# A change to a kernel

A Trainium2 kernel in raw Bass. Each change is traced through the code before it is run; then its result is given, and at the end why.

## The inputs

From the reference program:

~~~python
D_MODEL = 1024
BATCH = 1
SEQ = 512
DEPTH = 2
DEC_BATCH = 8
DEC_SEQ = 8
PAST_LEN = 2048
PAGE_SIZE = 128
N_A = DEPTH // 2
N_B = DEPTH - N_A
MEM_W = D_MODEL // 4
H_MEM = 4
MEM_HD = MEM_W // H_MEM
N_MEM = 256
RET_HD = 128
H_RET = (D_MODEL - MEM_W) // RET_HD
RET_W = H_RET * RET_HD
RET_CHUNK = 128
V_HD = 128
H_MLA = (D_MODEL - MEM_W) // V_HD
MLA_W = H_MLA * V_HD
Q_LORA = 384
KV_LORA = 256
NOPE = 128
ROPE = 64
Q_BLOCK = 128
D_FF = 4 * D_MODEL
ROPE_BASE = 10000.0
EPS = 1e-6
kernel_name = 'yoco_retention_mla_memory_decoder_step'
F32 = jnp.float32
~~~

The reference program's inputs, by name, type and shape:

~~~text
x_prompt: float32 [1, 512, 1024]
x_sample: float32 [8, 8, 1024]
mem_prompt: float32 [1, 256, 1024]
state_ret: float32 [1, 8, 6, 128, 128]
cache_mla: float32 [160, 128, 320]
cache_mem_k: float32 [2, 8, 256, 4, 64]
cache_mem_v: float32 [2, 8, 256, 4, 64]
page_table: int32 [8, 16]
a_norm1: float32 [1, 1024]
a_w_in: float32 [1, 1024, 3328]
a_w_out: float32 [1, 1024, 1024]
b_norm1: float32 [1, 1024]
b_w_in: float32 [1, 1024, 640]
b_q_norm: float32 [1, 384]
b_w_qb: float32 [1, 384, 1152]
b_w_out: float32 [1, 1024, 1024]
kv_norm: float32 [1024]
w_dkv: float32 [1024, 320]
kv_a_norm: float32 [256]
w_uk: float32 [6, 256, 128]
w_uv: float32 [6, 256, 128]
mem_norm: float32 [2, 1024]
w_mem_k: float32 [2, 1024, 256]
w_mem_v: float32 [2, 1024, 256]
mlp_norm: float32 [2, 1024]
w_up: float32 [2, 1024, 4096]
w_down: float32 [2, 4096, 1024]
final_norm: float32 [1024]
~~~

## The kernel

This version passes the check below. Parts that the changes do not touch are left out, as marked.

~~~python
from contextlib import ExitStack
import numpy as np
import concourse.bass as bass
from concourse import mybir
F32 = mybir.dt.float32
F32R = mybir.dt.float32r
I32 = mybir.dt.int32
ALU = mybir.AluOpType
ACT = mybir.ActivationFunctionType
AX = mybir.AxisListType.X
P = 128
D = 1024
KD = D // P
SEQ, NB, TS = 512, 8, 8
NS = NB * TS
ROWS = SEQ + NS
HALF = ROWS // 2
RT = SEQ // P
# ... lines 19 to 21 left out
H_MLA, Q_LORA, KV, NOPE, ROPE = 6, 384, 256, 128, 64
# ... lines 23 to 32 left out
MEM_UNITS = 2 * RT
# ... lines 34 to 39 left out
GROUP = 8
NGROUP = D_FF // (GROUP * P)
NEW = NS
CHUNK = 512
M_Q = 0
M_Z0 = M_Q + 2
M_MEM = M_Z0 + 4
M_Z = M_MEM + 4 * DEPTH - (M_MEM - M_Q)
M_OUT = [0, 0]
M_MLP = [0, 0]
M_OUT[0] = M_Z + 2 + 4 * H_RET
M_MLP[0] = M_OUT[0] + KD
# ... lines 52 to 54 left out
M_OUT[1] = M_QB + H_MLA + H_MLA // 2
M_MLP[1] = M_OUT[1] + KD
# ... lines 57 to 60 left out
LAP = 2 * GROUP
# ... lines 62 to 97 left out
def freed(n):
    return n - plain(max(0, min(n, M_OUT[1]) - M_QB))
X_BANK = [4, 6, 2, 4, 6, 4, 6, 4]
X_AFTER = {3: 0, 4: 1, 5: 3, 6: 4, 7: 5}
def m_z(h, part):
    return M_Z0 + part if h == 0 else M_Z + 2 + 4 * h + part
class Count:
# ... lines 105 to 111 left out
    def value(self):
        return self.n if self.i is None else self.i * self.lap + self.n
def at(pos, i, lap=LAP):
    return pos if i is None else i * lap + pos
def halves(ap):
    return ap.rearrange("p (a b) -> p a b", a=2)
def build(nc, t, o):
    with ExitStack() as ctx:
# ... lines 120 to 154 left out
        xsrow = take("xsrow", [NS, D])
        memrow = take("memrow", [P, 2, D])
# ... lines 157 to 190 left out
        qr = takeB("qr", [P, H_MLA // 2, ROWS])
# ... lines 192 to 244 left out
        ps = ctx.enter_context(nc.psum_tensor("ps", [P, 8, 512], F32))
# ... lines 246 to 248 left out
        mem_in, gain_in = sem("mem_in"), sem("gain_in")
        x_in = [sem(f"x_in{r}") for r in range(RT + 1)]
# ... lines 251 to 255 left out
        res_act = sem("res_act")
        memT_ready, memT_taken = sem("memT_ready"), sem("memT_taken")
        diag_ready, scale_taken = sem("diag_ready"), sem("scale_taken")
        x_hi, x_lo = sem("x_hi"), sem("x_lo")
# ... lines 260 to 282 left out
        qa_hi, qa_lo, qr_ready = sem("qa_hi"), sem("qa_lo"), sem("qr_ready")
# ... lines 284 to 299 left out
        for n in range(CHUNKS + 2):
            if n < CHUNKS:
                t_order += [("keys", n, u) for u in range(3)]
            if n % 4 == 1 and n < CHUNKS:
                t_order.append(("new", n // 4, 0))
            if n < CHUNKS:
                t_order += [("keys", n, u) for u in (3, 4)]
# ... lines 307 to 312 left out
        def t_done(what):
            kind, n, u = what
            if kind == "keys":
                return (l_keys_dve, n + 1) if u == 3 else (l_keys_act, 4 * n + min(u, 3) + 1)
            return {"new": l_new, "probs": l_probs, "back": l_back}[kind], n + 1
        def pair(b):
            return ps[:, b:b + 2, :].rearrange("p a b -> p (a b)")[:, 0:ROWS]
        def wcols(w, col, k=KD):
            return w[0:k * P, col:col + P].rearrange("(k p) n -> p k n", p=P)
        @block.sync
        def _(sp):
            def load(m, src, i=None, k=KD):
                if m >= NRAW or i is not None:
                    sp.wait_ge(wlo_ready, at(m - NRAW + 1, i))
                sp.dma_start(raw[:, m % NRAW, 0:k, :], src).then_inc(w_loaded[m % NRAW], 16)
# ... lines 328 to 336 stand in the diff
                        load(M_MEM + 4 * layer + 2 * which + j, wcols(w[layer], P * j))
            for h in range(1, H_RET):
                for part in range(4):
                    load(m_z(h, part), wcols(wa, RET_W * part + P * h))
            def out_and_mlp(layer, w_out):
                for j in range(KD):
                    load(M_OUT[layer] + j, wcols(w_out, P * j))
                m0 = M_MLP[layer]
                up, down = t["w_up"][layer], t["w_down"][layer]
                with sp.Fori(0, NGROUP) as i:
                    for j in range(GROUP):
                        load(m0 + j, up[:, bass.ds(i * (GROUP * P) + j * P, P)].rearrange("(k p) n -> p k n", p=P), i)
                    for j in range(KD):
                        load(m0 + GROUP + j, down[bass.ds(i * (GROUP * P), GROUP * P), P * j:P * j + P].rearrange("(k p) n -> p k n", p=P), i)
# ... lines 351 to 354 left out
            sp.wait_ge(wlo_ready, m - NRAW + 1)
            kr_w = t["w_dkv"][:, KV:CKR].rearrange("(k p) n -> p k n", p=P)
            for n in range(2):
                sp.dma_start(raw[:, m % NRAW, :, 64 * n:64 * n + 64], kr_w).then_inc(w_loaded[m % NRAW], 16)
            for j in range(5):
                load(M_BIN + j, wcols(t["b_w_in"][0], P * j))
            sp.wait_ge(acc_ready, M_KV + 3)
            sp.dma_start(table[:, :], t["page_table"].rearrange("(a b) n -> a (b n)", a=1)).then_inc(table_in, 16)
            sp.wait_ge(table_in, 16)
            def load_pages(n):
                for bb in range(2):
                    for g in range(4):
                        e = (2 * (n // 4) + bb) * NPAGES + 4 * (n % 4) + g
                        page = sp.value_load(table[0:1, e:e + 1], min_val=0, max_val=t["cache_mla"].shape[0] - 1)
                        sp.dma_start(pages[SLOT[n]][bb][:, g, :],
# ... lines 370 to 372 left out
            for n, j in enumerate(QB):
# ... lines 374 to 377 left out
                sp.wait_ge(wlo_ready, m - NRAW + 1)
                for a in range(2):
                    c = (NOPE + ROPE) * (2 * (j - H_MLA) + a) + NOPE
                    sp.dma_start(raw[:, m % NRAW, 0:3, 64 * a:64 * a + 64],
                                 wq[:, c:c + 64].rearrange("(k p) n -> p k n", p=P)).then_inc(w_loaded[m % NRAW], 16)
            sp.wait_ge(acc_ready, M_OUT[1])
            sp.wait_ge(wlo_ready, M_OUT[1])
            for n in range(1, CHUNKS):
                before = [x for x in range(n) if SLOT[x] == SLOT[n]]
                if before:
                    sp.wait_ge(l_pv, chunk_step(before[-1]) + 1)
                elif SLOT[n] == 4:
                    sp.wait_ge(out_dma, 16 * (2 * DEPTH + 2))
                    sp.wait_ge(u_sc, MEM_UNITS)
                load_pages(n)
            sp.wait_ge(l_pv, chunk_step(12) + 1)
            out_and_mlp(1, t["b_w_out"][0])
            for n in range(RT + 1):
                sp.wait_ge(y_row_dve, n + 1)
                dst = o["y_p"][0, P * n:P * n + P, :] if n < RT else o["y_s"].rearrange("b t d -> (b t) d")
                sp.dma_start(dst[:, 0:512], yrow[n][0:P if n < RT else NS, 0:512]).then_inc(y_out, 16)
            sp.wait_ge(y_out, 16 * (RT + 1))
            sp.wait_ge(y_out_act, 16 * (RT + 1))
# ... lines 401 to 406 left out
        def k_tiles(m):
            return 3 if M_QB <= m < M_OUT[1] else KD
        @block.gpsimd
        def _(pool):
# ... lines 411 to 413 left out
            pool.wait_ge(x_in[RT], 16)
            for dst, name in ((ropeC, "c_ropeC"), (ropeS, "c_ropeS")):
                pool.dma_start(dst[:, :], t[name]).then_inc(consts_in, 16)
            def sample_memory(layer):
                m = mem[layer]
                def keys(b):
                    if b >= 4:
                        pool.wait_ge(ms_tr, NB * layer + b - 3)
                    pool.dma_start(m["kc"][:, b % 4], t["cache_mem_k"][layer, b].rearrange("(r p) h d -> p r (h d)", p=P)).then_inc(ms_kc[b % 4], 16)
# ... lines 423 to 426 left out
                for b in range(4):
                    keys(b)
                for b in range(4):
                    values(b)
                for b in range(4, NB):
                    keys(b)
# ... lines 433 to 473 left out
        def _(pe):
            mm = pe.matmul
            def dense(m, hi, lo, n=HALF, i=None, ready=None, k=None, part=None, half=None, final=None):
                k = k or k_tiles(m)
                part = part or range(k)
                final = k - 1 if final is None else final
                if 0 in part and half != 1:
                    pe.wait_ge(wlo_ready, at(m + 1, i))
                    n_qb = m - 2 - M_QB
                    if i is None and 0 <= n_qb < len(QB) and QB[n_qb] < H_MLA:
                        pe.wait_ge(q_free, plain(n_qb + 1))
                    elif m >= 2 or i is not None:
                        pe.wait_ge(acc_free, at(freed(m - 1), i))
                s = m % NSPLIT
                cols = ((0, 0),) if n != HALF else ((0, 0), (1, HALF)) if half is None else ((half, HALF * half),)
                for kk in part:
                    if ready is not None:
# ... lines 491 to 496 left out
                    last.then_inc(left_ready if half == 0 else acc_ready, 1)
            def tiles(a):
                return lambda kk, col, n: a[:, kk, col:col + n]
            def stats(squares):
                pe.wait_ge(sq_used, squares)
                for c in range(2):
                    last = mm(ps[:, 4 + c, 0:HALF], ones[:, :], ss[:, HALF * c:HALF * c + HALF], start=True, stop=True)
                last.then_inc(ss_ps, 1)
            def warm(turns, bank):
                for _ in range(turns):
                    pe.transpose(ps[:, bank, 0:P], ident[:, :], ident[:, :])
            def x_turn(kk):
                b = X_BANK[kk]
                if kk in X_AFTER:
                    pe.wait_ge(x_lo, X_AFTER[kk] + 1)
                for r in range(RT + 1):
                    if kk == 0:
                        pe.wait_ge(x_in[r], 16)
                    if r < RT:
                        last = pe.transpose(ps[:, b, P * r:P * r + P], xrow[:, r, P * kk:P * kk + P], ident[:, :])
                    else:
                        last = pe.transpose(ps[:, b + 1, 0:NS], xsrow[:, P * kk:P * kk + P], ident[0:NS, 0:NS])
                last.then_inc(xT_ready, 1)
            def query_step(j, kk):
                if j and kk == 0:
                    pe.wait_ge(x_lo, 3)
                dense(M_Q + j, tiles(xh), tiles(xl), ready=(x_lo, lambda kk: kk + 1), part=range(kk, kk + 1))
            def row_scales():
                pe.wait_ge(diag_ready, 1)
                pe.wait_ge(gain_in, 16 * 3)
                pe.wait_ge(x_lo, 7)
                for r in range(RT):
                    mm(ps[:, 6, P * r:P * r + P], ones[:, :], t1[:, P * r:P * r + P], start=True, stop=True)
                mm(ps[:, 7, 0:NS], ones[0:NS, :], t1[0:NS, SEQ:ROWS], start=True, stop=True).then_inc(ss_ps, 1)
            def memory_turn(n):
                if n == 0:
                    pe.wait_ge(mem_in, 16 * 2)
                    pe.wait_ge(x_lo, KD)
                elif n == 2:
                    pe.wait_ge(scale_taken, 1)
                for kk in range(2):
                    for r in range(2):
                        last = pe.transpose(ps[:, 4 + n, 256 * kk + P * r:256 * kk + P * r + P],
                                            memrow[:, r, P * (2 * n + kk):P * (2 * n + kk) + P], ident[:, :])
                last.then_inc(memT_ready, 1)
            def memory_scales():
                pe.wait_ge(diag_ready, 2)
# ... lines 544 to 683 left out
            def z_tile(h, part, middle=None, u=None):
                for ks in (range(KD // 2), range(KD // 2, KD // 2 + 1), range(KD // 2 + 1, KD)):
                    dense(m_z(h, part), tiles(xh), tiles(xl), part=ks)
                    if middle and 0 in ks:
                        middle(h - 1)
                    if u is not None and KD // 2 in ks:
                        unit_half_a(u)
            def row_scales_between(h):
                row_scales()
            def scales_between(h):
                memory_scales()
            def keys_between(first):
                def middle(h):
                    sample_keys(0, first)
# ... lines 698 to 704 stand in the diff
            x_turn(3)
            query_step(0, 0)
            x_turn(4)
            query_step(0, 1)
            query_step(0, 2)
            query_step(1, 0)
            query_step(1, 1)
            x_turn(5)
            query_step(0, 3)
            query_step(1, 2)
            x_turn(6)
            query_step(1, 3)
# ... lines 717 to 759 left out
            for h in range(1, H_RET):
                for part in range(4):
                    u = unit_of(h, part)
                    def middle(h):
# ... lines 764 to 766 left out
                        if u is not None:
# ... lines 768 to 770 left out
                        if u is not None and part == 0:
# ... lines 772 to 774 left out
                    if u is not None and part % 2:
                        unit_values_a(u)
            def out_part(j, *part):
                dense(M_OUT[0] + j, tiles(mh), tiles(ml), part=part, final=H_RET - 1)
            last = H_RET - 1
            pe.wait_ge(me_lo, MEM_UNITS)
            warm(14, 7)
# ... lines 782 to 792 left out
            warm(24, 7)
            ret_back(last)
            warm(16, 7)
# ... lines 796 to 798 left out
            def out_and_mlp(layer):
                if layer == 1:
                    pe.wait_ge(uv_lo, 1)
                    for j in range(2):
                        dense(M_OUT[1] + j, tiles(mh), tiles(ml), half=1)
                for j in range(2, KD):
                    dense(M_OUT[layer] + j, tiles(mh), tiles(ml))
                x0 = (8, 24)[layer]
                m0, h0 = M_MLP[layer], GROUP * NGROUP * layer
                def group(g):
                    base = LAP * g
                    for j in range(GROUP):
                        if j == 0 and g == 0:
                            dense(m0, tiles(xh), tiles(xl), ready=(x_lo, lambda kk: x0 + kk + 1), part=range(KD - 2))
                            stats((8, 29)[layer])
                            dense(m0, tiles(xh), tiles(xl), ready=(x_lo, lambda kk: x0 + kk + 1), part=range(KD - 2, KD))
                        else:
                            dense(m0 + base + j, tiles(xh), tiles(xl))
                    for j in range(KD - 1):
                        dense(m0 + base + GROUP + j, tiles(mh), tiles(ml),
                              ready=(h_lo, lambda kk: h0 + GROUP * g + kk + 1) if j == 0 else None)
                    for half in range(2):
                        dense(m0 + base + LAP - 1, tiles(mh), tiles(ml), half=half)
# ... lines 822 to 838 left out
            def qb_tile(n):
                if n < M_OUT[1] - M_QB:
                    dense(M_QB + n, tiles(xh), tiles(xl), ready=(qa_lo, lambda kk: kk + 1) if n == 0 else None)
            sample_keys(1, 0)
            sample_keys(1, 1)
            qb_tile(0)
            sample_keys(1, 2)
            sample_keys(1, 3)
            qb_tile(1)
            qb_tile(2)
            sample_scores(1, 0)
            qb_tile(3)
            sample_keys(1, 4)
            sample_keys(1, 5)
            qb_tile(4)
# ... lines 854 to 856 left out
            qb_tile(5)
            sample_values(1, 0)
            sample_scores(1, 1)
            qb_tile(6)
            sample_back(1, 0)
            qb_tile(7)
            sample_turn(1, 1)
            qb_tile(8)
# ... lines 865 to 883 left out
            pe.wait_ge(acc_free, freed(M_OUT[1]))
            pe.wait_ge(q_free, H_MLA)
            pe.wait_ge(qr_ready, H_MLA // 2)
# ... lines 887 to 899 left out
            def turned(kind, n, u=0):
# ... lines 901 to 906 left out
                if kind == "keys":
# ... lines 908 to 926 left out
            for k in range(ITEMS):
# ... lines 928 to 930 left out
                if k >= TURNS:
                    if k == TURNS:
                        pe.wait_ge(uk_T, H_MLA)
                    turned("keys", 0, k - TURNS)
# ... lines 935 to 942 left out
            turned("keys", 0, 3)
# ... lines 944 to 952 left out
            def unit_scores(q):
# ... lines 954 to 961 left out
                else:
                    i, h = (q - MEM_UNITS) // H_MLA, (q - MEM_UNITS) % H_MLA
                    keys = P * (i + 1)
                    mm(ps[:, q % 2, 0:keys], qn[:, h, P * i:P * i + P], kn[:, h, 0:keys], start=True, stop=False)
                    last = mm(ps[:, q % 2, 0:keys], qr[:, h // 2, P * i:P * i + P], krz[:, h % 2, 0:keys], start=False, stop=True)
# ... lines 967 to 1049 left out
            def next_keys(n, u):
                if n > 0:
                    turned("keys", n, u)
            for n in range(-1, CHUNKS + 2):
# ... lines 1054 to 1068 left out
                turned("keys", n, 4)
# ... lines 1070 to 1077 left out
            dense(M_OUT[1], tiles(mh), tiles(ml), half=0)
            turned("back", PAIRS - 1)
            dense(M_OUT[1] + 1, tiles(mh), tiles(ml), half=0)
# ... lines 1081 to 1107 left out
        def _(act):
# ... lines 1109 to 1113 left out
            C = {s: Count(s) for s in (whi_ready, q_free, x_hi, sq_ready, h_hi, std_ready, mem_hi, kv_rows, gate_tanh, me_exp, me_pt,
                                       me_hi, ms_kT, ms_exp, ms_pt, ms_hi, r_act, r_std, r_hi, qa_hi, res_act, memT_taken, acc_free,
                                       kv_act, u_exp, u_pt, u_hi, l_keys_act, l_new, l_exp, l_alpha, uv_hi, y_ready, y_rms, y_row_act, y_sq)}
            f = act.activation
            def w_head(m, i=None):
                act.wait_ge(w_loaded[m % NRAW], at(loaded_value[m], i, 16 * LAP // NRAW))
                if m >= 2 or i is not None:
                    act.wait_ge(acc_ready, at(m - 1, i))
                k = k_tiles(m)
                do(f(wh[:, m % 2, 0:k, :], raw[:, m % NRAW, 0:k, :], ACT.Copy), C[whi_ready])
            def squares(src, n=ROWS):
                if C[sq_ready].n:
                    act.wait_ge(sq_used, C[sq_ready].n)
                do(f(sq[:, 0:n], src, ACT.Square), C[sq_ready])
            def root_table():
                do(f(vec[:, 60:61], vec[:, 60:61], ACT.Sqrt))
            def root(nth, width, out, n=HALF):
                root_table()
                act.wait_ge(ss_ps, nth)
                if n == HALF:
                    do(f(halves(out), ps[:, 4:6, 0:HALF], ACT.Sqrt, bias=EPS, scale=1.0 / width), C[std_ready])
                else:
# ... lines 1136 to 1148 stand in the diff
                do(f(scratch[0:rows, :], src, ACT.Square, accum_out=vec[0:rows, 48 + r:49 + r]))
            def x_head(kk):
                act.wait_ge(xT_ready, kk + 1)
                head(xh[:, kk, :], pair(X_BANK[kk]), G_A1 + kk, C[x_hi])
            def x_keep(kk):
                do(f(res[:, kk, :], pair(X_BANK[kk]), ACT.Copy), C[res_act])
            def row_roots():
                do(f(vec[0:NS, 48 + RT:49 + RT], vec[0:NS, 48 + RT:49 + RT], ACT.Sqrt, bias=EPS, scale=1.0 / D))
                do(f(vec[:, 48:48 + RT], vec[:, 48:48 + RT], ACT.Sqrt, bias=EPS, scale=1.0 / D), C[std_ready])
            def memory_squares(r):
                act.wait_ge(mem_in, 16 * 2)
                do(f(scratch[:, :], memrow[:, r, :], ACT.Square, accum_out=vec[:, 54 + r:55 + r]))
# ... lines 1161 to 1165 left out
            def query_tile(j):
                act.wait_ge(acc_ready, M_Q + j + 1)
                do(f(halves(qm[:, j, :]), acc(M_Q + j), ACT.Copy), C[acc_free])
# ... lines 1169 to 1200 left out
            def sample_heads(layer, g):
                act.wait_ge(ms_otr, 2 * layer + g + 1)
                for a in range(2):
                    for j in range(2):
                        src = ps[64 * a:64 * a + 64, 7, P * j:P * j + P].rearrange("p (b h t) -> p b h t", b=4, h=H_MEM)[:, :, 2 * j + a, :]
                        dst = mh[64 * a:64 * a + 64, 6 + j, SEQ + 32 * g:SEQ + 32 * g + 32].rearrange("p (b t) -> p b t", b=4)
                        do(f(dst, src, ACT.Copy), C[ms_hi])
# ... lines 1208 to 1214 left out
            def ret_back(h):
                act.wait_ge(r_mix, h + 1)
                do(f(mh[:, h, :], onorm[:, :, :].rearrange("p n e -> p (n e)")[:, 0:ROWS], ACT.Copy), C[r_hi])
            def gate(h):
                act.wait_ge(acc_free, freed(m_z(h, 3) + 1))
                do(f(t2[:, :], t1[:, :], ACT.Tanh, scale=0.5), C[gate_tanh])
            def z_tile(h, part, middle=None):
                w_head(m_z(h, part) + 1)
                if middle:
                    middle(h - 1)
                if part == 3:
                    gate(h)
# ... lines 1227 to 1235 stand in the diff
            x_head(3)
            x_head(4)
            x_keep(4)
            x_squares(0)
            x_head(5)
            x_squares(1)
            x_head(6)
            x_keep(6)
            x_head(7)
            x_squares(2)
            x_squares(3)
            x_squares(RT)
            row_roots()
            w_head(M_Z0)
# ... lines 1250 to 1254 left out
            w_head(M_Z0 + 1)
# ... lines 1256 to 1263 left out
            w_head(M_Z0 + 2)
# ... lines 1265 to 1267 left out
            w_head(M_Z0 + 3)
# ... lines 1269 to 1274 left out
            w_head(M_MEM)
# ... lines 1276 to 1285 left out
            w_head(M_MEM + 1)
# ... lines 1287 to 1290 left out
            w_head(M_MEM + 2)
            w_head(M_MEM + 3)
            sample_heads(0, 0)
            sample_exp(0, 1)
            w_head(M_MEM + 4)
            sample_turn(0, 1)
            w_head(M_MEM + 5)
            w_head(M_MEM + 6)
            w_head(M_MEM + 7)
            sample_heads(0, 1)
            kv_to_rows(0)
            kv_to_rows(1)
            w_head(m_z(1, 0))
            kv_to_rows(2)
            kv_to_rows(3)
            for h in range(1, H_RET):
                for part in range(4):
                    u = unit_of(h, part)
                    def middle(h):
# ... lines 1310 to 1313 left out
                        if u is not None:
# ... lines 1315 to 1320 left out
                    if u is not None and part % 2:
                        unit_values_a(u)
            last = H_RET - 1
            w_head(M_OUT[0] + 1)
            ret_rows(last)
            root_table()
            ret_out(last)
            ret_back(last)
            def out_and_mlp(layer, g_next):
                for j in range(KD):
                    w_head(M_OUT[layer] + j + 2)
                    act.wait_ge(acc_free, freed(M_OUT[layer] + j + 1))
                    squares(res[:, j, :])
                    head(xh[:, j, :], res[:, j, :], G_MLP + 8 * layer + j, C[x_hi])
                m0 = M_MLP[layer]
                root((3, 7)[layer], D, rstd[:, :])
# ... lines 1337 to 1346 stand in the diff
                            for c in range(2):
                                part = slice(HALF * c, HALF * c + HALF)
                                act.wait_ge(y_res, c + 1)
                                if c == 0:
                                    act.wait_ge(sq_used, C[sq_ready].n)
                                do(f(sq[:, part], res[:, j, part], ACT.Square), C[y_sq])
                                do(f(ytmp[:, j, part], res[:, j, part], ACT.Copy, scale=gain[:, G_FIN + j:G_FIN + j + 1]), C[y_ready])
                        elif last:
                            act.wait_ge(acc_free, freed(m + 1))
                            squares(res[:, j, :])
                            if g_next is not None:
                                head(xh[:, j, :], res[:, j, :], g_next + j, C[x_hi])
                            else:
                                do(f(ytmp[:, j, :], res[:, j, :], ACT.Copy, scale=gain[:, G_FIN + j:G_FIN + j + 1]), C[y_ready])
                        if m + 2 < M_END:
                            w_head(m + 2, i)
# ... lines 1363 to 1371 left out
            for m in range(M_KV, M_QB):
                for kk in range(3 * (m - M_KV), min(3 * (m - M_KV) + 3, KD)):
                    head(mh[:, kk, :], res[:, kk, :], G_B1 + kk, C[mem_hi])
                w_head(m + 2)
# ... lines 1376 to 1388 left out
            def qb_tile(n):
                m, j = M_QB + n, QB[n]
                if n == 0:
                    for c in range(2):
                        act.dma_start(uk[:, c, :, :], t["w_uk"][:, P * c:P * c + P, :].rearrange("h p n -> p h n")).then_inc(uk_in, 16)
                    act.wait_ge(qa_lo, 3)
                    for c in range(2):
                        act.dma_start(uv[:, c, :, :], t["w_uv"][:, P * c:P * c + P, :].rearrange("h p n -> p h n")).then_inc(uv_in, 16)
                if m + 2 < M_OUT[1]:
                    w_head(m + 2)
                if j < H_MLA:
                    act.wait_ge(acc_ready, m + 1)
                    do(f(halves(qn[:, j, :]), acc(m), ACT.Copy), C[q_free])
            sample_keys(1, 0)
            sample_keys(1, 1)
            qb_tile(0)
            sample_keys(1, 2)
            sample_keys(1, 3)
            qb_tile(1)
            qb_tile(2)
            qb_tile(3)
            sample_exp(1, 0)
            sample_keys(1, 4)
            sample_keys(1, 5)
            qb_tile(4)
            sample_turn(1, 0)
            sample_keys(1, 6)
            sample_keys(1, 7)
# ... lines 1417 to 1424 stand in the diff
                if not 0 <= n < CHUNKS:
                    return
                x = t_at["keys", n, u]
                act.wait_ge(l_tr, x + 1)
                if n >= 2:
                    act.wait_ge(l_sc, chunk_step(n - 2) + 1)
                do(f(cTs[n % 2][:, 4 * u:4 * u + 4, :], ps[:, 4 + x % 2, :].rearrange("p (g k) -> p g k", g=4), ACT.Copy), C[l_keys_act])
            for e in range(0, ITEMS, 2):
                if e == 2:
                    sample_heads(1, 1)
                if e == 12:
                    keys(0, 0)
# ... lines 1437 to 1442 left out
            def unit_exp(q):
# ... lines 1444 to 1454 left out
                else:
                    i = (q - MEM_UNITS) // H_MLA
                    keys = P * (i + 1)
                    do(f(mE[:, q % 2, 0:keys], ps[:, q % 2, 0:keys], ACT.Exp, bias=vec[:, v + 4:v + 5], scale=vec[:, 48 + i:49 + i],
                         accum_out=vec[:, v + 8:v + 9]), C[u_exp])
            def unit_turn(q):
# ... lines 1461 to 1465 left out
                keys = CHUNK if q < MEM_UNITS else P * ((q - MEM_UNITS) // H_MLA + 1)
                do(f(mPT[:, q % 2, 0:keys], ps[:, 2, 0:keys], ACT.Copy), C[u_pt])
# ... lines 1468 to 1493 left out
            def next_keys(n, u):
                if n > 0:
                    keys(n, u)
            keys(0, 1)
            keys(0, 2)
            act.wait_ge(out_dma, 16 * 2 * DEPTH)
            for n in range(-1, CHUNKS + 1):
# ... lines 1501 to 1510 left out
                keys(n, 4)
# ... lines 1512 to 1517 left out
            w_head(M_OUT[1])
            w_head(M_OUT[1] + 1)
# ... lines 1520 to 1538 left out
        def _(dve):
# ... lines 1540 to 1544 left out
            C = {s: Count(s) for s in (wlo_ready, acc_free, diag_ready, scale_taken, sq_used, mem_lo, x_lo, h_lo,
                                       me_max, me_norm, me_lo, ms_q, ms_max, ms_o, ms_lo, r_dve, r_masked, r_st, r_state, r_var, r_norm, r_mix, r_lo,
                                       c_done, c_row, qa_lo, qr_ready, uk_T, kv_dve, l_q, u_max, u_norm, u_lo,
                                       l_keys_dve, l_probs, l_back, l_max, l_o, l_fin, uv_lo, y_inv, y_row_dve, y_res, y_ss)}
            tt, stt, ts, copy = dve.tensor_tensor, dve.scalar_tensor_tensor, dve.tensor_scalar, dve.tensor_copy
            def w_tail(m, i=None):
                dve.wait_ge(whi_ready, at(m + 1, i))
                k = k_tiles(m)
                do(tt(wl[:, m % 2, 0:k, :], raw[:, m % NRAW, 0:k, :], wh[:, m % 2, 0:k, :].bitcast(F32), ALU.subtract), C[wlo_ready])
            def tail(dst, src, g, hi, count):
                do(stt(dst, src, gain[:, g:g + 1], hi.bitcast(F32), ALU.mult, ALU.subtract), count)
            def add_squares(first, n=ROWS):
                dve.wait_ge(sq_ready, C[sq_used].n + 1)
                if first is None:
                    do(tt(ss[:, 0:n], ss[:, 0:n], sq[:, 0:n], ALU.add), C[sq_used])
                else:
                    if first:
                        dve.wait_ge(ss_ps, first)
                    do(copy(ss[:, 0:n], sq[:, 0:n]), C[sq_used])
            def invert(nth, out):
                dve.wait_ge(std_ready, nth)
                do(dve.reciprocal(out, out))
            def scaled(m, out, r):
                dve.wait_ge(acc_ready, m + 1)
                do(tt(halves(out), acc(m), halves(r), ALU.mult), C[acc_free])
            def x_keep(kk):
                dve.wait_ge(x_hi, kk + 1)
                do(copy(res[:, kk, :], pair(X_BANK[kk])))
            def x_tail(kk):
                if kk % 2 == 0:
                    dve.wait_ge(res_act, kk // 2 + 1)
                dve.wait_ge(x_hi, kk + 1)
                tail(xl[:, kk, :], pair(X_BANK[kk]), G_A1 + kk, xh[:, kk, :], C[x_lo])
            def row_diagonals():
                dve.wait_ge(std_ready, 1)
                dve.wait_ge(gain_in, 16 * 3)
                do(dve.reciprocal(vec[:, 48:48 + RT], vec[:, 48:48 + RT]))
                do(dve.reciprocal(vec[0:NS, 48 + RT:49 + RT], vec[0:NS, 48 + RT:49 + RT]))
                do(ts(t1[0:NS, SEQ:ROWS], ident[0:NS, 0:NS], vec[0:NS, 48 + RT:49 + RT], None, ALU.mult))
                for r in range(RT):
                    do(ts(t1[:, P * r:P * r + P], ident[:, :], vec[:, 48 + r:49 + r], None, ALU.mult), C[diag_ready] if r == RT - 1 else own)
            def row_scales():
                dve.wait_ge(ss_ps, 1)
                do(copy(rstd[:, :], pair(6)), C[scale_taken])
            def memory_diagonals():
                dve.wait_ge(std_ready, 2)
                do(dve.reciprocal(vec[:, 54:56], vec[:, 54:56]))
# ... lines 1592 to 1640 left out
            def sample_sum(layer, g):
                dve.wait_ge(ms_exp, 2 * layer + g + 1)
                do(dve.reciprocal(vec[:, 35:36], vec[:, 34:35]))
# ... lines 1644 to 1646 left out
            def sample_low(layer, g):
                dve.wait_ge(ms_hi, 4 * (2 * layer + g + 1))
                for a in range(2):
                    for j in range(2):
                        src = ps[64 * a:64 * a + 64, 7, P * j:P * j + P].rearrange("p (b h t) -> p b h t", b=4, h=H_MEM)[:, :, 2 * j + a, :]
                        sl = (slice(64 * a, 64 * a + 64), 6 + j, slice(SEQ + 32 * g, SEQ + 32 * g + 32))
                        do(tt(ml[sl].rearrange("p (b t) -> p b t", b=4), src,
                              mh[sl].bitcast(F32).rearrange("p (b t) -> p b t", b=4), ALU.subtract),
                           C[ms_lo] if a and j else own)
# ... lines 1656 to 1723 left out
                do(stt(z[:, h % 2, 3, :], t2[:, :], 1.0, t1[:, :], ALU.add, ALU.mult))
            def z_tile(h, part, middle=None, end=None):
                w_tail(m_z(h, part) + 1)
                if middle:
                    middle(h - 1)
                z_take(h, part)
                if end:
                    end(h - 1)
                if part == 3:
                    gate(h)
            do(dve.memset(gn[:, :], 1.0))
            do(dve.memset(mem[0]["qblk"][:, :, :, :], 0.0))
# ... lines 1736 to 1743 stand in the diff
            x_keep(3)
            x_tail(3)
            x_tail(4)
            x_keep(5)
            x_tail(5)
            x_tail(6)
            x_keep(7)
            x_tail(7)
            w_tail(M_Z0)
            row_diagonals()
            w_tail(M_Z0 + 1)
            row_scales()
# ... lines 1756 to 1762 left out
            w_tail(M_Z0 + 2)
# ... lines 1764 to 1767 left out
            w_tail(M_Z0 + 3)
# ... lines 1769 to 1773 left out
            w_tail(M_MEM)
# ... lines 1775 to 1782 left out
            w_tail(M_MEM + 1)
            memory_tail(1, 6)
            memory_tail(1, 7)
            sample_sum(0, 0)
            memory_tile(0)
            sample_norm(0, 0)
            w_tail(M_MEM + 2)
# ... lines 1790 to 1792 left out
            w_tail(M_MEM + 3)
            sample_low(0, 0)
            memory_tile(2)
            w_tail(M_MEM + 4)
            sample_sum(0, 1)
            memory_tile(3)
            sample_norm(0, 1)
            w_tail(M_MEM + 5)
            memory_tile(4)
            w_tail(M_MEM + 6)
            w_tail(M_MEM + 7)
            memory_tile(5)
            sample_low(0, 1)
            memory_tile(6)
            w_tail(m_z(1, 0))
            memory_tile(7)
            dve.wait_ge(consts_in, 16 * 8)
            for h in range(1, H_RET):
                for part in range(4):
                    u = unit_of(h, part)
                    def middle(h):
                        if u is not None and part % 2 == 0:
# ... lines 1815 to 1817 left out
                        if u is not None and part % 2 == 0:
                            unit_norm_a(u)
                    def end(h):
                        (ret_scores, ret_update, ret_out, ret_back)[part](h)
                        if u is not None and part % 2:
# ... lines 1823 to 1825 left out
            w_tail(M_OUT[0] + 1)
# ... lines 1827 to 1831 left out
            def out_and_mlp(layer, g_next):
                for j in range(KD):
                    add_residual(M_OUT[layer] + j, j)
                    w_tail(M_OUT[layer] + j + 2)
                    add_squares((2, 6)[layer] if j == 0 else None)
                    dve.wait_ge(x_hi, C[x_lo].n + 1)
                    tail(xl[:, j, :], res[:, j, :], G_MLP + 8 * layer + j, xh[:, j, :], C[x_lo])
                m0, h0 = M_MLP[layer], GROUP * NGROUP * layer
                invert((3, 7)[layer], rstd[:, :])
                def group(base, i=None):
                    last = i is None
                    for j in range(GROUP):
# ... lines 1844 to 1852 stand in the diff
                            for c in range(2):
                                dve.wait_ge(*((acc_ready, M_END) if c else (left_ready, 2 * NGROUP + 2)))
                                part = slice(HALF * c, HALF * c + HALF)
                                do(tt(res[:, j, part], res[:, j, part], ps[:, 2 * (m % 2) + c, 0:HALF], ALU.add), C[y_res])
                                dve.wait_ge(y_sq, c + 1)
                                do(tt(ss[:, part], ss[:, part], sq[:, part], ALU.add), C[y_ss])
                            continue
                        add_residual(m, j, i)
                        if last:
                            add_squares((3, 7)[layer] if j == 0 else None)
                            if g_next is not None:
                                dve.wait_ge(x_hi, C[x_lo].n + 1)
                                tail(xl[:, j, :], res[:, j, :], g_next + j, xh[:, j, :], C[x_lo])
                        if m + 2 < M_END:
                            w_tail(m + 2, i)
                with dve.Fori(0, NGROUP - 1) as i:
                    for c, lap in ((C[wlo_ready], LAP), (C[acc_free], LAP), (C[h_lo], GROUP)):
                        c.enter(i, lap)
                    group(0, i)
                for c in (C[wlo_ready], C[acc_free], C[h_lo]):
                    c.leave(NGROUP - 1)
# ... lines 1874 to 1887 stand in the diff
                do(tt(t1[:, :], t1[:, :], t2[:, :], ALU.add))
                for nth, (out, a, b) in enumerate(outs):
                    do(tt(out, t1[a:b, :], r[a:b, :], ALU.mult), signal if nth == len(outs) - 1 else own)
            dve.wait_ge(b_in, 16 * 4)
            def input_tails(first, stop):
                for kk in range(first, stop):
                    dve.wait_ge(mem_hi, 16 + kk + 1)
                    tail(ml[:, kk, :], res[:, kk, :], G_B1 + kk, mh[:, kk, :], C[mem_lo])
            for m in range(M_KV, M_QB):
                if m < M_KV + 2:
                    if m > M_KV:
                        input_tails(3, 6)
                    scaled(m, cT[:, m - M_KV, :], rstd[:, :])
                    w_tail(m + 2)
# ... lines 1902 to 1904 left out
                elif m == M_KV + 2:
                    do(dve.memset(krz[:, :, :], 0.0))
                    input_tails(6, KD)
                    rotary(m, ((krz[0:64, 0, :], 0, 64), (krz[64:P, 1, :], 64, P)), rstd[:, :], own, m + 2)
                elif m < M_BIN + 3:
                    j = m - M_BIN
                    scaled(m, qa[:, j, :], rstd[:, :])
                    w_tail(m + 2)
                    add_squares(5 if j == 0 else None)
                    dve.wait_ge(qa_hi, j + 1)
                    tail(xl[:, j, :], qa[:, j, :], G_BQ + j, xh[:, j, :], C[qa_lo])
                else:
                    scaled(m, qm[:, m - M_BIN - 3, :], rstd[:, :])
                    w_tail(m + 2)
                    if m == M_BIN + 3:
                        do(dve.memset(mem[1]["qblk"][:, :, :, :], 0.0))
                        invert(5, rcn[:, :])
                    else:
                        for c in range(2):
# ... lines 1924 to 1930 stand in the diff
                    rows = vec[:, 42:42 + RT]
                    do(dve.reciprocal(rows, rows))
# ... lines 1933 to 1939 stand in the diff
            qb_tile(1)
            qb_tile(2)
            sample_max(1, 0)
            qb_tile(3)
            sample_sum(1, 0)
            qb_tile(4)
# ... lines 1946 to 1954 stand in the diff
            def norms(rows, heads):
                size = rows.stop - rows.start
                return rqs[rows, :].rearrange("p (b t) -> p b t", t=TS).unsqueeze(1).to_broadcast([size, heads, NB, TS])
            def rope_queries(half, which):
                for a in range(2):
                    do(tt(qs[64 * half:64 * half + 64, which, :, :].rearrange("p b (j a t) -> p a j b t", a=2, t=TS)[:, a],
                          qr[64 * a:64 * a + 64, :, SEQ:ROWS].rearrange("p j (b t) -> p j b t", t=TS),
                          norms(slice(64 * a, 64 * a + 64), H_MLA // 2), ALU.mult))
            for k in range(ITEMS):
                if k == 3:
                    sample_low(1, 1)
                if k == 6:
# ... lines 1967 to 1986 left out
            def latent_queries(half, which, c, count=own):
                rows, src = (slice(0, P), slice(0, P)) if half is None else (slice(64 * half[0], 64 * half[0] + 64), slice(64 * half[1], 64 * half[1] + 64))
                do(tt(qs[rows, which, :, :].rearrange("p b (h t) -> p h b t", t=TS),
                      ps[src, 6 + c, 0:H_MLA * NS].rearrange("p (h b t) -> p h b t", h=H_MLA, t=TS), norms(src, H_MLA), ALU.mult), count)
            def unit_max(q):
                if not 0 <= q < UNITS:
                    return
                v = 16 * (q % 2)
                dve.wait_ge(u_sc, q + 1)
                if q < MEM_UNITS:
                    do(dve.reduce_max(vec[:, v:v + 2], ps[:, q % 2, :].rearrange("p (b m) -> p b m", b=2), AX))
                    do(ts(vec[:, v + 4:v + 6], vec[:, v:v + 2], -MEM_SCALE, None, ALU.mult), C[u_max])
                else:
                    i = (q - MEM_UNITS) // H_MLA
                    last = ps[:, q % 2, P * i:P * i + P]
                    do(tt(last, last, diag[:, :], ALU.add))
                    do(dve.reduce_max(vec[:, v:v + 1], ps[:, q % 2, 0:P * (i + 1)], AX))
                    do(ts(vec[:, v + 4:v + 5], vec[:, v:v + 1], vec[:, 52 + i:53 + i], None, ALU.mult), C[u_max])
# ... lines 2005 to 2023 left out
            def keys(n, u):
                if not 0 <= n < CHUNKS:
                    return
                x = t_at["keys", n, u]
                dve.wait_ge(l_tr, x + 1)
                if n >= 2:
                    dve.wait_ge(l_sc, chunk_step(n - 2) + 1)
                do(copy(cTs[n % 2][:, 4 * u:4 * u + 4, :], ps[:, 4 + x % 2, :].rearrange("p (g k) -> p g k", g=4)), C[l_keys_dve])
# ... lines 2032 to 2061 left out
                if s % 5 == 0:
                    do(copy(vec[:, 40:41], total))
                    do(copy(sA[:, :], ps[:, 7, 0:KV]), C[l_o])
                else:
                    dve.wait_ge(l_alpha, s - s // 5)
                    alpha = vec[:, 38 + s % 2:39 + s % 2]
                    do(stt(vec[:, 40:41], vec[:, 40:41], alpha, total, ALU.mult, ALU.add))
                    do(stt(sA[:, :], sA[:, :], alpha, ps[:, 7, 0:KV], ALU.mult, ALU.add), C[l_o])
                if s % 5 == 4:
                    do(dve.reciprocal(vec[:, 41:42], vec[:, 40:41]))
                    if s >= 5:
                        dve.wait_ge(l_tr, t_at["back", s // 5 - 1, 0] + 1)
                    do(ts(sO[:, :], sA[:, :], vec[:, 41:42], None, ALU.mult), C[l_fin])
# ... lines 2075 to 2086 stand in the diff
                if 0 <= n - 2 < CHUNKS and (n - 2) % 4 == 0:
                    sample_update(5 * ((n - 2) // 4))
                unit_norm(2 * (n - 1) + 1)
                unit_norm(2 * n)
                unit_values(2 * (n - 2) + 1)
                if 0 <= n - 1 < CHUNKS:
                    sample_max(chunk_step(n - 1))
                if 0 <= n - 2 < CHUNKS:
                    sample_update(chunk_step(n - 2))
                if n > 0:
                    keys(n, 3)
                unit_values(2 * (n - 1))
                if 0 <= n < CHUNKS and n % 4 == 0:
                    sample_max(5 * (n // 4))
                unit_max(2 * n + 1)
                if n % 4 == 2 and n > 2:
                    back(n // 4 - 1)
                if n >= 0:
                    unit_max(2 * (n + 1))
            probs(CHUNKS - 1)
            unit_values(UNITS - 1)
            w_tail(M_OUT[1])
            sample_update(chunk_step(CHUNKS - 1))
            w_tail(M_OUT[1] + 1)
# ... lines 2111 to 2160 left out
_INS = ["x_prompt", "x_sample", "mem_prompt", "state_ret", "cache_mla", "cache_mem_k", "cache_mem_v", "page_table",
# ... lines 2162 to 2179 left out
~~~

## The check

Each version is built for the chip and then run in the instruction-level simulator with its race detector on. The run must end, and the outputs must be finite and agree with the reference within bounds. A version can fail by a data race, a semaphore race, a deadlock, NaN or inf, wrong values, a read of memory that it has not written, or a refusal by the build. The simulator fills memory that was never written with NaN and refuses most reads of bytes that still belong to an earlier tile.

## Change 1, to the kernel above

~~~diff
--- before.py
+++ after.py
@@ -328,9 +328,12 @@
             for dst, name in ((ident, "c_ident"), (gain, "gains"), (ones, "c_ones")):
                 sp.dma_start(dst[:, :], t[name]).then_inc(gain_in, 16)
             wa = t["a_w_in"][0]
-            sp.wait_ge(x_in[RT], 16)
+            sp.wait_ge(x_in[RT - 1], 16)
             for part in range(4):
                 load(m_z(0, part), wcols(wa, RET_W * part))
+                if part == 0:
+                    for n in range(2):
+                        sp.dma_start(memrow[:, n, :], t["mem_prompt"][0, P * n:P * n + P, :]).then_inc(mem_in, 16)
             for layer in range(DEPTH):
                 for which, w in enumerate((t["w_mem_k"], t["w_mem_v"])):
                     for j in range(2):
@@ -698,7 +701,7 @@
                     sample_keys(0, first + 1)
                 return middle
             pe.wait_ge(gain_in, 16 * 3)
-            warm(20, 0)
+            warm(8, 0)
             x_turn(0)
             x_turn(1)
             x_turn(2)
@@ -1136,13 +1139,11 @@
                     do(f(out, ps[:, 4, 0:n], ACT.Sqrt, bias=EPS, scale=1.0 / width), C[std_ready])
             def head(dst, src, g, count):
                 do(f(dst, src, ACT.Copy, scale=gain[:, g:g + 1]), count)
+            act.dma_start(xsrow[:, :], t["x_sample"].rearrange("b t d -> (b t) d")).then_inc(x_in[RT], 16)
             for n in range(RT):
                 act.dma_start(xrow[:, n, :], t["x_prompt"][0, P * n:P * n + P, :]).then_inc(x_in[n], 16)
-            act.dma_start(xsrow[:, :], t["x_sample"].rearrange("b t d -> (b t) d")).then_inc(x_in[RT], 16)
             for j in range(2):
                 act.dma_start(raw[:, M_Q + j, :, :], wcols(t["a_w_in"][0], 4 * RET_W + P * j)).then_inc(w_loaded[M_Q + j], 16)
-            for n in range(2):
-                act.dma_start(memrow[:, n, :], t["mem_prompt"][0, P * n:P * n + P, :]).then_inc(mem_in, 16)
             def x_squares(r):
                 act.wait_ge(x_in[r], 16)
                 rows, src = (P, xrow[:, r, :]) if r < RT else (NS, xsrow[:, :])
@@ -1227,9 +1228,9 @@
             act.wait_ge(gain_in, 16 * 3)
             do(f(vec[:, 60:61], ones[:, 0:1], ACT.Sqrt))
             x_head(0)
-            x_head(1)
             x_keep(0)
             w_head(M_Q)
+            x_head(1)
             x_head(2)
             x_keep(2)
             w_head(M_Q + 1)
@@ -1337,10 +1338,10 @@
                 def group(base, i=None):
                     last = i is None
                     for j in range(GROUP):
+                        w_head(m0 + base + j + 2, i)
                         act.wait_ge(acc_free, at(freed(m0 + base + j + 1), i))
                         do(f(t2[:, :], t1[:, :], ACT.Square))
                         do(f(mh[:, j, :], t2[:, :], ACT.Copy), C[h_hi])
-                        w_head(m0 + base + j + 2, i)
                     for j in range(KD):
                         m = m0 + base + GROUP + j
                         if last and m == M_END - 1:
@@ -1417,8 +1418,8 @@
             qb_tile(5)
             qb_tile(6)
             sample_exp(1, 1)
+            sample_heads(1, 0)
             qb_tile(7)
-            sample_heads(1, 0)
             sample_turn(1, 1)
             qb_tile(8)
             def keys(n, u):
@@ -1736,8 +1737,8 @@
             dve.wait_ge(gain_in, 16 * 3)
             C[acc_free].n = 2
             x_tail(0)
+            w_tail(M_Q)
             x_keep(1)
-            w_tail(M_Q)
             x_tail(1)
             x_tail(2)
             w_tail(M_Q + 1)
@@ -1844,9 +1845,9 @@
                         m = m0 + base + j
                         dve.wait_ge(acc_ready, at(m + 1, i))
                         do(stt(halves(t1[:, :]), acc(m), 0.0, halves(rstd[:, :]), ALU.max, ALU.mult), C[acc_free])
+                        w_tail(m + 2, i)
                         dve.wait_ge(h_hi, at(h0 + base // 2 + j + 1, i, GROUP))
                         do(tt(ml[:, j, :], t2[:, :], mh[:, j, :].bitcast(F32), ALU.subtract), C[h_lo])
-                        w_tail(m + 2, i)
                     for j in range(KD):
                         m = m0 + base + GROUP + j
                         if last and m == M_END - 1:
@@ -1874,14 +1875,16 @@
                 group(LAP * (NGROUP - 1))
             out_and_mlp(0, G_KVN)
             invert(4, rstd[:, :])
-            def rotary(m, outs, r, signal, between=None):
+            def rotary(m, outs, r, signal, between=None, inside=None):
                 dve.wait_ge(acc_ready, m + 1)
                 do(tt(halves(t1[:, :]), acc(m), halves(ropeCb[:, :]), ALU.mult))
-                if between is not None and between < M_OUT[1]:
-                    w_tail(between)
                 for a in range(4):
                     b = 32 * (a ^ 1)
                     do(tt(halves(t2[32 * a:32 * a + 32, :]), acc(m)[b:b + 32], halves(ropeSb[b:b + 32, :]), ALU.mult), C[acc_free] if a == 3 else own)
+                if inside is not None:
+                    inside()
+                if between is not None and between < M_OUT[1]:
+                    w_tail(between)
                 if r is None:
                     do(tt(outs, t1[:, :], t2[:, :], ALU.add), signal)
                     return
@@ -1924,7 +1927,7 @@
                             do(stt(cT[:, c, :], cT[:, c, :], gain[:, G_KVA + c:G_KVA + c + 1], rcn[:, :], ALU.mult, ALU.mult),
                                C[c_done] if c else own)
             mem_queries(1)
-            def qb_tile(n):
+            def qb_tile(n, inside=None):
                 m, j = M_QB + n, QB[n]
                 if n == 0:
                     invert(6, rqs[:, :])
@@ -1933,7 +1936,7 @@
                     do(ts(vec[:, 48:48 + RT], rows, MLA_SCALE, None, ALU.mult))
                     do(ts(vec[:, 52:52 + RT], rows, -MLA_SCALE, None, ALU.mult))
                 if j >= H_MLA:
-                    rotary(m, qr[:, j - H_MLA, :], None, C[qr_ready], m + 2)
+                    rotary(m, qr[:, j - H_MLA, :], None, C[qr_ready], m + 2, inside)
                 elif m + 2 < M_OUT[1]:
                     w_tail(m + 2)
             qb_tile(0)
@@ -1946,9 +1949,10 @@
             qb_tile(5)
             sample_norm(1, 0)
             sample_max(1, 1)
-            qb_tile(6)
-            sample_sum(1, 1)
-            sample_low(1, 0)
+            def first_samples():
+                sample_sum(1, 1)
+                sample_low(1, 0)
+            qb_tile(6, first_samples)
             qb_tile(7)
             qb_tile(8)
             sample_norm(1, 1)
@@ -2075,12 +2079,12 @@
             dve.wait_ge(ab_ps, 1)
             latent_queries(None, 0, 0)
             latent_queries(None, 1, 1, C[l_q])
-            unit_max(0)
-            keys(0, 3)
             latent_queries((1, 0), 3, 0)
             latent_queries((0, 1), 4, 0)
             latent_queries((1, 0), 4, 1)
             latent_queries((0, 1), 5, 1, C[l_q])
+            unit_max(0)
+            keys(0, 3)
             dve.wait_ge(out_dma, 16 * 2 * DEPTH)
             for n in range(-1, CHUNKS + 1):
                 probs(n - 2)
~~~

### Trace

1. Hunks in order.
 - SP: gate `x_in[RT]` becomes `x_in[RT - 1]`; the two `memrow` DMAs (`mem_in`) move onto SP after the load of `m_z(0, 0)`.
 - PE: `warm(20, 0)` becomes `warm(8, 0)`, bank 0.
 - ACT start: the `xsrow` DMA goes first; the `memrow` DMAs leave.
 - ACT: `x_head(1)` moves after `x_keep(0)` and `w_head(M_Q)`.
 - ACT MLP `group`: `w_head(m0 + base + j + 2, i)` moves ahead of the `acc_free` wait.
 - ACT: `sample_heads(1, 0)` moves before `qb_tile(7)`.
 - DVE: `w_tail(M_Q)` moves before `x_keep(1)`.
 - DVE MLP `group`: `w_tail(m + 2, i)` moves before the `h_hi` wait.
 - DVE `rotary`: `w_tail(between)` moves after the four `t2` products; a new `inside` callback runs before it.
 - DVE `qb_tile(6)` takes `first_samples` (`sample_sum(1, 1)`, `sample_low(1, 0)`) as `inside`.
 - DVE: `unit_max(0)` and `keys(0, 3)` move after the second four latent copies.

2. Input DMAs. Could a `mem_in` wait pass before both halves land? Both waits are for `16 * 2`, the sum of exactly two DMAs of 16, so only full completion of both satisfies them. The Trainium skill says that partial counts of DMAs sharing a semaphore prove nothing; here only the total is used. `x_in[r]` is one semaphore per DMA, so reordering the ACT queue changes no meaning. `x_turn(0)` still waits on `x_in[r]` for each r, 4 included, and `x_squares(RT)` waits on `x_in[4]`. SP now waits on `x_in[3]`, which ACT's fourth row DMA raises; ACT issues these without waiting, so SP cannot stall. The SP wait protected no buffer: tiles 2 to 5 go into `raw` slots under the rule in `load`. Pool's `x_in[RT]` wait passes sooner, ahead of DMAs into constants and sample caches.

3. `warm(8, 0)`. Fewer transposes into bank 0, before `dense(M_Q)` writes that bank on the same engine. Nothing reads the warm results before the dense matmuls overwrite them.

4. Start-up on ACT and DVE. ACT: `x_head(0)` (x_hi 1), `x_keep(0)` (res_act 1), `w_head(0)` (whi 1), `x_head(1)` (x_hi 2), `x_head(2)`, `x_keep(2)`, `w_head(1)`. DVE: `x_tail(0)` needs res_act 1 and x_hi 1; `w_tail(0)` needs whi 1; `x_keep(1)` needs x_hi 2; `x_tail(1)`; `x_tail(2)` needs res_act 2; `w_tail(1)`. Is there a cycle? `w_head(0)` has no `acc_ready` wait because m < 2, and it waits only on its load. PE runs `x_turn(0..2)` without a `x_lo` wait, then `x_turn(3)` needs x_lo 1, `query_step(0, 0)` needs wlo 1 and x_lo 1, and `x_turn(4)` needs x_lo 2. Every producer comes earlier.
 Bank conflicts: `x_head(1)` reads 6 and 7 while DVE's `x_tail(0)` reads 4 and 5; `x_head(2)` is on 2 and 3 while DVE handles tile 1 on 6 and 7. Since `x_tail(0)` waits for res_act 1, both ACT reads of 4 and 5 are over first. Closed.

5. MLP groups. `w_head(m)` overwrites `wh[m % 2]` and waits `acc_ready >= m - 1`. With m = m0+j+2 that is m0+j+1, meaning tile j is complete, the very tile that used this slot. The wait travels with the call.
 First trip, j = 0: PE finishes tile 0; ACT casts weights 2; DVE takes `acc_ready`, writes t1, raises `acc_free`; DVE's `w_tail(2)` needs whi for tile 2, already ahead of anything else ACT owes; ACT then squares t1 into t2 and raises `h_hi`; DVE subtracts. Would the old placement on one engine alone have made a cycle? With both moved, ACT waits only on its load and on PE before the cast, and DVE's tail waits only on that cast.
 Middle trip, j = 4: t1 is rewritten by DVE only after `h_hi` of j = 3, because tt(3) precedes stt(4). t2 is rewritten by ACT only after `acc_free` of tile 4, which follows tt(3) on DVE. Last, j = 7: the cast for tile 9 (second down tile) waits for up tile 7; `w_tail(9)` replaces the `wl` slot whose reader, tile 7, DVE itself awaited. The first down tile then needs `h_lo` 8 and wlo 9, both supplied.
 `mh[:, 0, :]` in the next group is still written after the `acc_free` wait, which implies an up tile finished after all earlier down tiles. Counts per lap stay 16 for whi and wlo and 8 for `h_hi` and `h_lo`, and the `Fori` offsets are untouched.

6. `rotary`. acc is read by the t1 product and four t2 products, with `acc_free` on a == 3 still after the last read. `w_tail(between)` needs the cast of m+2, which needs `acc_ready >= m + 1`, already met. For m = M_KV + 2, ACT does heads 6 and 7 and then `w_head(m + 2)`; the tails DVE runs first depend on those heads only. No cycle.

7. `qb_tile(6, first_samples)`. Can DVE stall inside it? `sample_sum(1, 1)` waits ms_exp 4, from `sample_exp(1, 1)`, which follows `sample_max(1, 1)`, already issued by DVE. `sample_low(1, 0)` waits ms_hi 12, from `sample_heads(1, 0)`, which waits ms_otr 3. Going by names, that comes from `sample_back(1, 0)` on PE, its body left out, right after PE's `qb_tile(6)`; it needs `sample_norm(1, 0)`, which DVE ran before. PE's tile 6 used a tail from DVE's `qb_tile(4)`. ACT meets `sample_heads` after `w_head(M_QB + 8)`, which needs only tile 6. Tile 8's tail is later, and PE asks for it only after `sample_turn(1, 1)`. No cycle on printed lines.

8. Do the inserted calls harm live data? `rotary` holds t1 and t2 across them; `sample_sum` writes vec[:, 35] and `sample_low` writes `ml[6..7]` at sample columns. `sample_norm(1, 0)` has already run before vec 35 changes. `ml` and `mh` inputs of the earlier projections are done, since PE is past tile 6. Bank 7 is read by ACT, then by DVE after ms_hi 12: ordered. Dense banks are 0 to 3.

9. Is the callback always called? It runs only when `QB[6] >= H_MLA`; `QB` is among left-out lines, so this cannot be confirmed. Were tile 6 a plain one, the sample calls would vanish and waits on `ms_lo` would starve. Passing `inside` for exactly this tile suggests a rope tile, but no printed line settles it.

10. Latent copies. All six read banks 6 and 7 under the single `ab_ps` wait, and the first two already read every row of both banks. The moved four wait on nothing new, so l_q 2 arrives earlier. `unit_max(0)` and `keys(0, 3)` keep their `u_sc` and `l_tr` waits, and nothing before them on DVE now waits on their consumers. No wait is lost: rewriting 6 and 7 had to follow l_q 2 before as well.

11. Weighing: no printed fault. The riskiest access is `sample_low(1, 0)` inside `rotary`, closed by `dve.wait_ge(ms_hi, 4 * (2 * layer + g + 1))` and ACT's moved `sample_heads`. The residue is the unseen `QB[6]`, whose bad case would be a hang. The forecast is a pass.

Verdict before the run: it passes the check (chance of passing: 84 in 100).

### Result

The version passed the check.

## Why change 1 passed

A near version failed with a data race:

~~~text
PsumBankConflict: PSUM bank conflict (core 0): Activation READ(ps) and the earlier DVE READ(ps) both use PSUM bank 4, partitions 0-31, and nothing orders them: the earlier instruction is DVE instruction #3 and engine Activation is only synchronized with DVE instructions through #0.
[cut]
~~~

From that version to this one:

~~~diff
--- before.py
+++ after.py
@@ -513,6 +513,4 @@
                 if kk in X_AFTER:
                     pe.wait_ge(x_lo, X_AFTER[kk] + 1)
-                    if X_AFTER[kk] % 2 == 0:
-                        pe.wait_ge(res_act, X_AFTER[kk] // 2 + 1)
                 for r in range(RT + 1):
                     if kk == 0:
@@ -526,5 +524,4 @@
                 if j and kk == 0:
                     pe.wait_ge(x_lo, 3)
-                    pe.wait_ge(res_act, 2)
                 dense(M_Q + j, tiles(xh), tiles(xl), ready=(x_lo, lambda kk: kk + 1), part=range(kk, kk + 1))
             def row_scales():
@@ -532,5 +529,4 @@
                 pe.wait_ge(gain_in, 16 * 3)
                 pe.wait_ge(x_lo, 7)
-                pe.wait_ge(res_act, 4)
                 for r in range(RT):
                     mm(ps[:, 6, P * r:P * r + P], ones[:, :], t1[:, P * r:P * r + P], start=True, stop=True)
@@ -1233,7 +1229,7 @@
             do(f(vec[:, 60:61], ones[:, 0:1], ACT.Sqrt))
             x_head(0)
+            x_keep(0)
             w_head(M_Q)
             x_head(1)
-            x_keep(0)
             x_head(2)
             x_keep(2)
@@ -1577,4 +1573,6 @@
                 do(copy(res[:, kk, :], pair(X_BANK[kk])))
             def x_tail(kk):
+                if kk % 2 == 0:
+                    dve.wait_ge(res_act, kk // 2 + 1)
                 dve.wait_ge(x_hi, kk + 1)
                 tail(xl[:, kk, :], pair(X_BANK[kk]), G_A1 + kk, xh[:, kk, :], C[x_lo])
~~~

The easiest place to break is the start-up read of transposed tile 0. `pair(X_BANK[0])` is banks 4 and 5, and three instructions read it: ACT's `x_head(0)` and `x_keep(0)`, and DVE's `x_tail(0)`. In `x_tail`, `dve.wait_ge(x_hi, kk + 1)` orders DVE after `x_head` only. The line that orders it after `x_keep` is `dve.wait_ge(res_act, kk // 2 + 1)` for even kk, with `res_act` raised by `x_keep`.

The near version had no such wait, and its ACT ran `w_head(M_Q)` and `x_head(1)` before `x_keep(0)`. Its message reports an Activation read and an earlier DVE read on bank 4, partitions 0-31, with nothing ordering them; the pair is likely `x_keep(0)` and `x_tail(0)`. The added wait is what removes the fault. Running `x_keep(0)` ahead of `w_head(M_Q)` and `x_head(1)` only lets that wait clear sooner; alone it would order nothing.

The deciding rule is that two engines may not access one bank and quadrant unordered, reads included. It stands in the message and in the Trainium skill's PSUM page, which measured `PSUM_COLLISION` for ScalarE read against VectorE read.

PE's reuse is covered too: `x_turn(3)` rewrites bank 4 after `x_lo` 1, which follows `res_act` 1.

On a chip. No chip run of this version is shown, and a pass in the simulator leaves that open.

The trace in hindsight. The forecast was right. Step 4 decided it: it put `res_act` 1 before `x_tail(0)` and found both ACT reads of banks 4 and 5 over by then. Recounted values hold, among them `acc_ready` m0+j+1 for the cast of tile j+2, `ms_exp` 4, `ms_otr` 3 and `ms_hi` 12. The last step named `sample_low(1, 0)` as the riskiest access, while the near run broke at the start-up reads. Step 9 left `QB[6]` open because `QB` is not printed; the pass shows that no wait starved and the outputs agreed, so the callback very likely ran, though no printed line states it. Step 7 relied on the unprinted body of `sample_back`, and the end of the run without deadlock agrees with it.

To carry over. When ACT reads of a PSUM tile are reordered and DVE reads the same bank, check that a wait orders DVE's read and the last ACT read, directly or through another engine, since a wait on an earlier ACT read alone leaves the later one unordered and read against read counts as a conflict.
